# A change to a kernel

A Trainium2 kernel in Tile. Each change is traced through the code before it is run; then its result is given, and at the end why.

## The inputs

From the reference program:

~~~python
D_MODEL = 1024
BATCH = 1
SEQ = 2048
DEPTH = 1
CTX_LEN = 256
GRID_W = 64
N_MIXERS = 4
BRANCH_W = D_MODEL // 2
MIX_W = N_MIXERS * BRANCH_W
HEAD_DIM = 64
N_HEADS_A = BRANCH_W // HEAD_DIM
A_CONV = 4
RG_C = 8.0
B_CONV = 3
C_CONV = 31
POOL_WINDOWS = (2, 4, 8, 16)
POOL_GROUP = BRANCH_W // len(POOL_WINDOWS)
N_IN_SLOTS = 11
IN_W = N_IN_SLOTS * BRANCH_W
RMS_EPS = 1e-6
LN_EPS = 1e-5
kernel_name = "hybrid_parallel_group_flow_backbone"
_drawn_inputs = setup_inputs
def setup_inputs(seed: int = 0) -> dict:
    key = jax.random.key(seed)
    ks = jax.random.split(key, 26)
    f32 = jnp.float32
    nrm = lambda k, shape, s: jax.random.normal(k, shape, f32) * s
    u = jax.random.uniform(ks[12], (DEPTH, 2, BRANCH_W), f32, minval=0.9, maxval=0.999)
    pa = u ** (1.0 / RG_C)
    a_lam = jnp.log(pa) - jnp.log1p(-pa)
    return {
        "x": nrm(ks[0], (BATCH, SEQ, D_MODEL), 1.0),
        "c": nrm(ks[1], (BATCH, D_MODEL), 1.0),
        "ctx": nrm(ks[2], (BATCH, CTX_LEN, D_MODEL), 1.0),
        "c_ctx": nrm(ks[3], (D_MODEL,), 1.0),
        "mod_w": nrm(ks[4], (DEPTH, D_MODEL, 3 * D_MODEL), 0.5 * D_MODEL ** -0.5),
        "mod_b": nrm(ks[5], (DEPTH, 3 * D_MODEL), 0.02),
        "norm_g": 1.0 + nrm(ks[6], (DEPTH, D_MODEL), 0.05),
        "w_in": nrm(ks[7], (DEPTH, D_MODEL, IN_W), D_MODEL ** -0.5),
        "w_out": nrm(ks[8], (DEPTH, MIX_W, D_MODEL), MIX_W ** -0.5),
        "a_conv": nrm(ks[9], (DEPTH, 2, A_CONV, BRANCH_W), A_CONV ** -0.5),
        "a_wr": nrm(ks[10], (DEPTH, 2, N_HEADS_A, HEAD_DIM, HEAD_DIM), HEAD_DIM ** -0.5),
        "a_br": nrm(ks[11], (DEPTH, 2, BRANCH_W), 0.1),
        "a_wi": nrm(ks[13], (DEPTH, 2, N_HEADS_A, HEAD_DIM, HEAD_DIM), HEAD_DIM ** -0.5),
        "a_bi": nrm(ks[14], (DEPTH, 2, BRANCH_W), 0.1),
        "a_lam": a_lam,
        "b_conv": nrm(ks[15], (DEPTH, B_CONV, BRANCH_W), B_CONV ** -0.5),
        "c_conv": nrm(ks[16], (DEPTH, C_CONV, BRANCH_W), C_CONV ** -0.5),
        "c_ln_g": 1.0 + nrm(ks[17], (DEPTH, BRANCH_W), 0.05),
        "c_ln_b": nrm(ks[18], (DEPTH, BRANCH_W), 0.02),
        "c_pw": nrm(ks[19], (DEPTH, BRANCH_W, BRANCH_W), BRANCH_W ** -0.5),
        "c_pw_b": nrm(ks[20], (DEPTH, BRANCH_W), 0.02),
        "d_w": nrm(ks[21], (DEPTH, len(POOL_WINDOWS), POOL_GROUP, POOL_GROUP), POOL_GROUP ** -0.5),
        "d_b": nrm(ks[22], (DEPTH, len(POOL_WINDOWS), POOL_GROUP), 0.02),
        "d_scale": 1.0 + nrm(ks[23], (DEPTH, BRANCH_W), 0.1),
        "final_g": 1.0 + nrm(ks[24], (D_MODEL,), 0.05),
    }
def setup_inputs(seed=0):
    import zlib
    import numpy as np
    out = dict(_drawn_inputs(seed))
    spreads = {}
    factors = {'ctx': 200.0,
     'a_br': 8.0,
     'a_bi': 5.6,
     'c_ln_g': 22.802,
     'c_ln_b': 55.519,
     'c_pw_b': 41.663,
     'd_b': 8.0,
     'd_scale': 6.321,
     'c_ctx': 2.73}
    for name, (base, spread) in spreads.items():
        noise = np.random.default_rng([zlib.crc32(name.encode()), seed]).standard_normal(out[name].shape)
        drawn = base * np.exp(spread * noise) if base else spread * noise
        out[name] = __import__('jax').numpy.asarray(drawn.astype(out[name].dtype))
    for name, factor in factors.items():
        out[name] = (out[name] * factor).astype(out[name].dtype)
    return out
~~~

## The kernel

This version passes the check below. Parts that the changes do not touch are left out, as marked.

~~~python
from contextlib import ExitStack
import concourse.bass as bass
import concourse.tile as tile
from concourse import mybir
from concourse.masks import make_identity
from concourse._compat import with_exitstack
F32 = mybir.dt.float32
F32R = mybir.dt.float32r
AF = mybir.ActivationFunctionType
ALU = mybir.AluOpType
MUL, ADD, SUB = ALU.mult, ALU.add, ALU.subtract
P = 128
T = 2048
D = 1024
TC = 256
W = 512
NK = D // P
NQ = W // P
NB = T // 512
GW = 64
GR = T // GW
WINS = (2, 4, 8, 16)
RG_C = 8.0
RMS_EPS = 1e-6
LN_EPS = 1e-5
R_C, R_CK, R_MODB, R_NG, R_ACONV, R_BR, R_BI, R_LAM, R_BCONV, R_CCONV = 0, 2, 4, 10, 12, 20, 22, 24, 26, 29
R_LNG, R_LNB, R_PWB, R_DB, R_DSC, R_ALL = 60, 61, 62, 63, 64, 65
R_EARLY = 12
URGENT = 1000000
JOBS = (
# ... lines 31 to 33 left out
VA, ZA, BB, BC, BV, ZB, CA, CG, ZC, DV, ZD = range(11)
# ... lines 35 to 39 left out
):
    nc = tc.nc
    PSUM = bass.MemoryType.PSUM
    const = ctx.enter_context(tc.tile_pool(name="const", bufs=1))
    big = ctx.enter_context(tc.tile_pool(name="big", bufs=4))
    mid = ctx.enter_context(tc.tile_pool(name="mid", bufs=3))
    wst_p = ctx.enter_context(tc.tile_pool(name="wst", bufs=2))
    wp = ctx.enter_context(tc.tile_pool(name="wp", bufs=3))
    lru_p = ctx.enter_context(tc.tile_pool(name="lru", bufs=4))
    acc_p = ctx.enter_context(tc.tile_pool(name="acc", bufs=1))
    zp = ctx.enter_context(tc.tile_pool(name="zp", bufs=3))
    bp = ctx.enter_context(tc.tile_pool(name="bp", bufs=2))
    sm = ctx.enter_context(tc.tile_pool(name="sm", bufs=2))
    dram = ctx.enter_context(tc.tile_pool(name="dram", bufs=1, space=bass.MemoryType.DRAM))
    pm = ctx.enter_context(tc.tile_pool(name="pm", bufs=4, space=PSUM))
    pa = ctx.enter_context(tc.tile_pool(name="pa", bufs=2, space=PSUM))
    pg = ctx.enter_context(tc.tile_pool(name="pg", bufs=2, space=PSUM))
    def l4(name, dt=F32, shape=(P, 1024)):
        return lru_p.tile(list(shape), dt, tag="l4", name=name)
    def z2(name, shape=(P, 512)):
        return zp.tile(list(shape), F32, tag="z2", name=name)
    def b2(name):
        return bp.tile([P, 512], F32, tag="b2", name=name)
    def mid_t(name, shape, dt=F32):
        return mid.tile(list(shape), dt, tag="mid", name=name)
    def main_ps(name):
        return pm.tile([P, 512], F32, tag="pm", name=name)
    def aux_ps(name):
        return pa.tile([P, 512], F32, tag="pa", name=name)
    def gate_ps(name):
        return pg.tile([P, 512], F32, tag="pg", name=name)
    def follow(later, earlier, reason):
        dep = mybir.DependencyInfo(mybir.DependencyClass.NoSync, mybir.DependencyReason.DATA)
        tc.add_manual_dep(later.ins, earlier.ins.name, dep, reason=reason)
    def split(hi, lo, src, sub=None):
        nc.scalar.activation(hi, src, AF.Copy)
        (sub or nc.vector).tensor_tensor(lo, src, hi.bitcast(F32), op=SUB)
    rows1 = z2("rows1", shape=(R_EARLY, W))
    for eng, r, n, src in (
        (nc.scalar, R_C, 2, c.rearrange("b (h w) -> (b h) w", w=W)),
        (nc.scalar, R_CK, 2, c_ctx.rearrange("(h w) -> h w", w=W)),
        (nc.gpsimd, R_MODB, 6, mod_b.rearrange("l (h w) -> (l h) w", w=W)),
        (nc.gpsimd, R_NG, 2, norm_g.rearrange("l (h w) -> (l h) w", w=W)),
    ):
        with tc.high_priority(offset=3 * URGENT):
            eng.dma_start(rows1[r : r + n, :], src)
    modw_t = [big.tile([P, NK, D], F32, tag="big", name=f"modw{part}") for part in range(2)]
    def load_modw(kk):
        for part in (1, 0):
            e = part * D + 256 * kk
            nc.sync.dma_start(
                modw_t[part][:, :, 256 * kk : 256 * kk + 256],
                mod_w[0, :, e : e + 256].rearrange("(k p) e -> p k e", p=P),
            )
    xs = [[l4(f"xt{i}") for i in range(4)]]
    def load_x(b):
        for i in range(4):
            nc.sync.dma_start(xs[b][i], x[0, (4 * b + i) * P : (4 * b + i + 1) * P, :])
    with tc.high_priority(offset=2 * URGENT):
# ... lines 99 to 102 left out
    ident = const.tile([P, P], F32, name="ident")
    with tc.high_priority(offset=3 * URGENT):
        make_identity(nc, ident)
    onesm = const.tile([P, P], F32R, name="onesm")
    nc.scalar.activation(onesm, ident, AF.Copy, bias=1.0 / W, scale=0.0)
    fixed = const.tile([P, 4], F32, name="fixed")
# ... lines 109 to 111 left out
    pt = const.tile([P, NQ, R_ALL], F32, name="pt")
    def par(r, q):
        return pt[:, q, r : r + 1]
    def transpose_rows(rows, r0, n):
        ps = aux_ps("pps")
        for q in range(NQ):
            nc.tensor.transpose(ps[:, q * P : q * P + n], rows[:, q * P : (q + 1) * P], ident[:n, :n])
        nc.vector.tensor_copy(pt[:, :, r0 : r0 + n], ps.rearrange("p (q n) -> p q n", n=P)[:, :, :n])
    with tc.high_priority(offset=3 * URGENT):
        transpose_rows(rows1, 0, R_EARLY)
    sc = const.tile([P, NK, 2], F32, name="sc")
    schl = const.tile([P, NK, 4], F32R, name="schl")
    pick = const.tile([4, 2], F32, name="pick")
    nc.vector.tensor_tensor(pick, ident[:4, 0:2], ident[:4, 2:4], op=ADD)
    modw_hl = big.tile([P, 2, 2, NK, 256], F32R, tag="big", name="modwhl")
    gk = const.tile([P, NK], F32, name="gk")
    mb = const.tile([P, 24], F32, name="mb")
    with tc.high_priority(offset=3 * URGENT):
# ... lines 130 to 135 left out
    mod = const.tile([P, 3, NK, 2], F32, name="mod")
    smul = const.tile([P, NK, 2], F32, name="smul")
    def mod_products(which, w, acc):
        nc.vector.tensor_scalar(acc, w(0), sc[:, 0, which : which + 1], None, op0=MUL)
        for k in range(1, NK):
            nc.vector.scalar_tensor_tensor(acc, w(k), sc[:, k, which : which + 1], acc, op0=MUL, op1=ADD)
    def mod_sums(part, e0, n, which, acc):
        ps = aux_ps("modps")
        for e in range(n):
            nc.tensor.matmul(ps[:, 2 * e : 2 * e + 2], lhsT=acc[:, e * P : (e + 1) * P], rhs=ones2, start=True, stop=True)
        m = part * NK + e0
        nc.vector.tensor_tensor(mod[:, part, e0 : e0 + n, which], ps[:, : 2 * n : 2], mb[:, m : m + n], op=ADD)
    def mod_scale(s, which):
        return nc.vector.scalar_tensor_tensor(smul[:, s, which], mod[:, 1, s, which], 1.0, gk[:, s], op0=ADD, op1=MUL)
    mod_end = [None]
    def modulation_pair(kk):
        cols = slice(256 * kk, 256 * kk + 256)
        ps = aux_ps("modps")[:4, :]
# ... lines 154 to 175 left out
        for w in range(2):
            mod_end[0] = mod_scale(slice(2 * kk, 2 * kk + 2), w)
    def mod_tile(part, e, which, acc, ws):
        n = NK // len(ws)
        for i, t in enumerate(ws):
            r, col = i * n * P, part * D + e * P
            nc.sync.dma_start(t, mod_w[0, r : r + n * P, col : col + P].rearrange("(k p) e -> p k e", p=P))
        mod_products(which, lambda k: ws[k // n][:, k % n, :], acc)
    def prepare(xs, which, dst, junk, first=None):
        n = len(xs)
        ss = sm.tile([P, 2, 4], F32, tag="ss", name="ss")
        rs = sm.tile([P, 4], F32, tag="rs", name="rs")
# ... lines 188 to 194 left out
        ss = ss[:, 0, :], ss[:, 1, :]
        nc.vector.tensor_tensor(ss[0][:, :n], ss[0][:, :n], ss[1][:, :n], op=ADD)
        ss = ss[0]
# ... lines 198 to 226 left out
    def prepare_block(b, xs, first=None):
        t = big.tile([P, NK, 2, 512], F32R, tag="big", name=f"hb{b}")
        prepare(
            xs, 0, lambda kk: (t[:, 2 * kk : 2 * kk + 2, 0, :], t[:, 2 * kk : 2 * kk + 2, 1, :]),
            lambda i, u: t[:, 2 * i + u, u, :] if b > 0 else gate_ps("xsq"), first,
        )
        hb.append(t)
    def load_w(slot, q, spare=False, sub=None):
        col = slot * W + q * P
        res = []
        with tc.high_priority(offset=URGENT):
            for hf in range(2):
                ws = wst_p.tile([P, 4, P], F32, tag="wst", name="ws")
                r = hf * 512
                nc.sync.dma_start(ws, w_in[0, r : r + 512, col : col + P].rearrange("(k p) e -> p k e", p=P))
                if spare and hf == 1:
                    both = acc_p.tile([P, 2, 4, P], F32R, tag="acc", name="whl")
                    wh, wl = both[:, 0], both[:, 1]
                else:
                    wh = wp.tile([P, 4, P], F32R, tag="wh", name="wh")
                    wl = wp.tile([P, 4, P], F32R, tag="wl", name="wl")
                split(wh, wl, ws, sub)
                res.append((wh, wl))
        return res
    def passes(w, k):
        wh, wl = w[k // 4]
        return ((wh[:, k % 4, :], 0), (wh[:, k % 4, :], 1), (wl[:, k % 4, :], 0))
    def project(slot, q, evac):
        w = load_w(slot, q)
        for pr in range(2):
            ps = [main_ps(f"ps{slot}_{q}_{2 * pr + u}") for u in range(2)]
            for k in range(NK):
                for n, (wk, part) in enumerate(passes(w, k)):
                    for u in range(2):
                        nc.tensor.matmul(
                            ps[u], lhsT=wk, rhs=hb[2 * pr + u][:, k, part, :],
                            start=(k == 0 and n == 0), stop=(k == NK - 1 and n == 2),
                        )
            with tc.high_priority(offset=URGENT):
                for u in range(2):
                    evac(2 * pr + u, ps[u])
    def project_two(jobs, before=lambda b: None):
        ws = [load_w(slot, q, j == 1, nc.gpsimd if len(hb) == 1 else None) for j, (slot, q, _) in enumerate(jobs)]
        for b in range(NB):
            before(b)
            for j, (slot, q, evac) in enumerate(jobs):
                ps = main_ps(f"ps{slot}_{q}_{b}")
                for k in range(NK):
                    for n, (wk, part) in enumerate(passes(ws[j], k)):
                        nc.tensor.matmul(
                            ps, lhsT=wk, rhs=hb[b][:, k, part, :],
                            start=(k == 0 and n == 0), stop=(k == NK - 1 and n == 2),
                        )
                with tc.high_priority(offset=URGENT):
                    evac(b, ps)
    st = const.tile([P, NQ, 2], F32, name="st")
    lasts = const.tile([P, NQ, 2], F32, name="lasts")
    def gate_weights(q):
        gw = bp.tile([P, 4, P], F32, tag="b2", name="gw")
        nc.gpsimd.memset(gw, 0.0)
        for g, src in enumerate((a_wr, a_wi)):
            for hh in range(2):
                s = slice(hh * 64, hh * 64 + 64)
                nc.sync.dma_start(
                    gw[s, :, s].rearrange("p (n g) o -> p n g o", g=2)[:, :, g, :],
                    src[0, :, 2 * q + hh].rearrange("n i o -> i n o"),
                )
        return gw
    def split_gate_weights(q):
        gh = sm.tile([P, 4, P], F32R, tag="gwh", name="gwh", bufs=1)
        gl = sm.tile([P, 4, P], F32R, tag="gwl", name="gwl", bufs=1)
        split(gh, gl, gate_weights(q))
        return gh, gl
    last_act = [None]
    def lru_block(v, base, n, q, d, gw, init, tile4):
        w0 = R_ACONV + 4 * d
        o = base if d == 0 else base + 3
        xc = tile4("xc")
        nc.vector.tensor_scalar(xc, v[:, o : o + n], par(w0, q), None, op0=MUL)
        for k in range(1, 4):
            nc.vector.scalar_tensor_tensor(xc, v[:, o + k : o + k + n], par(w0 + k, q), xc, op0=MUL, op1=ADD)
        if n == TC:
            terms = ((gw, xc),)
        else:
            xh, xl = tile4("xh", F32R), tile4("xl", F32R)
            split(xh, xl, xc)
            terms = ((gw[0], xh), (gw[0], xl), (gw[1], xh))
        sig = []
        for g, bias in ((1, R_BI + d), (0, R_BR + d)):
            pss = []
            for u in range(0, n, 512):
                m = min(512, n - u)
                ps = gate_ps("gps")[:, :m]
                for i, (w, xx) in enumerate(terms):
                    nc.tensor.matmul(
                        ps, lhsT=w[:, 2 * d + g, :], rhs=xx[:, u : u + m], start=(i == 0), stop=(i == len(terms) - 1)
                    )
                pss.append((u, m, ps))
            dst = tile4("gate")
            for u, m, ps in pss:
                nc.scalar.activation(dst[:, u : u + m], ps, AF.Sigmoid, bias=par(bias, q))
            sig.append(dst)
        ig, r = sig
        a = tile4("a")
        nc.scalar.activation(a, r, AF.Exp, scale=nsp8[:, q, d : d + 1])
        nc.scalar.activation(r, r, AF.Tanh, scale=sp8[:, q, d : d + 1])
        nc.vector.tensor_tensor(ig, ig, xc, op=MUL)
        nc.scalar.activation(xc, a, AF.Square)
        nc.vector.scalar_tensor_tensor(xc, xc, 1.0, r, op0=ADD, op1=MUL)
        last_act[0] = nc.scalar.activation(xc, xc, AF.Sqrt)
        nc.vector.tensor_tensor(ig, ig, xc, op=MUL)
        if d == 0:
            nc.vector.tensor_tensor_scan(xc, a, ig, init, op0=MUL, op1=ADD)
        else:
            nc.vector.tensor_tensor_scan(xc[:, ::-1], a[:, ::-1], ig[:, ::-1], init, op0=MUL, op1=ADD)
        return xc
    def dram_t(name):
        return [dram.tile([P, 1024], F32, name=f"{name}_{pr}", tag=f"{name}_{pr}") for pr in range(2)]
    y_d = {(g, q): dram_t(f"y{g}{q}") for g in "abcd" for q in range(NQ)}
    dv_d = [dram_t(f"dv{q}") for q in range(NQ)]
    u_d = [dram_t(f"u{q}") for q in range(NQ)]
    PARTS = {
        (0, 0): ("a11", "s2", "s3", "s4"), (0, 1): ("a12", "s4"),
        (1, 0): ("s1", "s2", "s3", "s4"), (1, 1): ("a22", "s1", "s2", "s4"),
    }
    cat_d = {
        (name, h): dram.tile([P, 4, 8, P], F32, name=f"cat{name}{h}", tag=f"cat{name}{h}")
        for name in ("a11", "a12", "a22", "s1", "s2", "s3", "s4") for h in range(2)
    }
    begun = set()
    def to_cat(b, ch, y):
        second = ch < 4 or ch >= 12
        j = (ch if ch < 4 else ch - 8) if second else ch - 4
        for name in PARTS[b // 2, int(second)]:
            key = (name, b % 2, j)
            nc.gpsimd.dma_start(
                cat_d[name, b % 2][:, :, j, :], y.rearrange("p (i t) -> p i t", t=P),
                **({"accum_op": ADD} if key in begun else {}),
            )
            begun.add(key)
    def gated(g, q):
        ch = 4 * "abcd".index(g) + q
        def one(b, ps):
            sz = z2("sz")
            nc.scalar.activation(sz, ps, AF.Silu)
            if g == "c":
                nc.gpsimd.dma_start(y_d[g, q][b // 2][:, 512 * (b % 2) : 512 * (b % 2 + 1)], sz)
                return
            yt = z2("yt")
            nc.sync.dma_start(yt, y_d[g, q][b // 2][:, 512 * (b % 2) : 512 * (b % 2 + 1)])
            nc.vector.tensor_tensor(sz, sz, yt, op=MUL)
            to_cat(b, ch, sz)
        return one
    def c_slots(q):
        v = mid_t("vc", (P, T + 30))
        nc.gpsimd.memset(v[:, 0:15], 0.0)
        nc.gpsimd.memset(v[:, T + 15 : T + 30], 0.0)
        def ev_g(b, ps):
            nc.scalar.activation(v[:, 15 + 512 * b : 15 + 512 * (b + 1)], ps, AF.Sigmoid)
        def ev_a(b, ps):
            s = v[:, 15 + 512 * b : 15 + 512 * (b + 1)]
            nc.vector.tensor_tensor(s, ps, s, op=MUL)
        return v, ev_g, ev_a
    def c_conv31(v, q):
        for pr in range(2):
            o = 1024 * pr
            acc = acc_p.tile([P, 1024], F32, tag="acc", name="cacc")
            nc.vector.tensor_scalar(acc, v[:, o : o + 1024], par(R_CCONV, q), None, op0=MUL)
            for k in range(1, 31):
                nc.vector.scalar_tensor_tensor(acc, v[:, o + k : o + k + 1024], par(R_CCONV + k, q), acc, op0=MUL, op1=ADD)
            nc.gpsimd.dma_start(u_d[q][pr], acc)
    def group_c(q):
        v, ev_g, ev_a = c_slots(q)
        project(CG, q, ev_g)
        project(CA, q, ev_a)
        c_conv31(v, q)
    with tc.high_priority(offset=URGENT):
        prepare_block(0, xs[0], modulation_pair)
    def mid_pair():
        xm = [mid_t(f"xm{i}", (P, 2, D)) for i in range(2)]
        return [xm[i // 2][:, i % 2, :] for i in range(4)]
    xs.append(mid_pair())
    load_x(1)
    xs.append([l4(f"xt{i}") for i in range(4)])
    load_x(2)
    xs.append(mid_pair())
    load_x(3)
    def next_block(b):
        if b > 0:
            with tc.high_priority(offset=URGENT):
                prepare_block(b, xs[b])
    v0, ev_g, ev_a = c_slots(0)
    project_two([(CG, 0, ev_g), (CA, 0, ev_a)], next_block)
    rows2 = z2("rows2", shape=(R_ALL - R_EARLY, W))
    for r, n, src in (
        (R_ACONV, 8, a_conv.rearrange("l n k w -> (l n k) w")), (R_BR, 2, a_br.rearrange("l n w -> (l n) w")),
        (R_BI, 2, a_bi.rearrange("l n w -> (l n) w")), (R_LAM, 2, a_lam.rearrange("l n w -> (l n) w")),
# ... lines 424 to 426 left out
    ):
        nc.sync.dma_start(rows2[r - R_EARLY : r - R_EARLY + n, :], src)
    transpose_rows(rows2, R_EARLY, R_ALL - R_EARLY)
    lam = pt[:, :, R_LAM : R_LAM + 2]
    sp8 = const.tile([P, NQ, 2], F32, name="sp8")
    nsp8 = const.tile([P, NQ, 2], F32, name="nsp8")
    softplus = const.tile([P, 3, NQ, 2], F32, name="softplus")
    l1, l2, l3 = (softplus[:, i] for i in range(3))
    nc.scalar.activation(l1, lam, AF.Abs)
    nc.scalar.activation(l1, l1, AF.Exp, scale=-1.0)
    nc.vector.tensor_scalar(l2, l1, 2.0, None, op0=ADD)
    nc.vector.reciprocal(l2, l2)
    nc.vector.tensor_tensor(l1, l1, l2, op=MUL)
    nc.vector.tensor_tensor(l2, l1, l1, op=MUL)
    nc.vector.memset(l3, 1.0 / 19.0)
    for n in (17, 15, 13, 11, 9, 7, 5, 3, 1):
        nc.vector.tensor_tensor(l3, l3, l2, op=MUL)
        nc.vector.tensor_scalar(l3, l3, 1.0 / n, None, op0=ADD)
    nc.vector.tensor_tensor(l3, l3, l1, op=MUL)
    nc.vector.tensor_scalar(l2, lam, -1.0, 0.0, op0=MUL, op1=ALU.max)
    nc.vector.scalar_tensor_tensor(l3, l3, 2.0, l2, op0=MUL, op1=ADD)
    nc.vector.tensor_scalar(sp8, l3, RG_C, None, op0=MUL)
    nc.vector.tensor_scalar(nsp8, l3, -RG_C, None, op0=MUL)
    def context():
        def ctx_tiles():
            t = l4("lctx", shape=(P, 4, TC))
            it = iter(range(4))
            return lambda name: t[:, next(it), :]
        ct = [l4(f"ct{i}") for i in range(2)]
        for i in range(2):
            nc.sync.dma_start(ct[i], ctx_in[0, i * P : (i + 1) * P, :])
        hc = [mid_t(f"hc{i}", (P, 4, 2, TC), F32R) for i in range(2)]
        def dst(kk):
            t = hc[kk // 2][:, 2 * (kk % 2) : 2 * (kk % 2) + 2]
            return t[:, :, 0, :], t[:, :, 1, :]
        with tc.high_priority(offset=URGENT):
            prepare(ct, 1, dst, lambda i, u: gate_ps("xsq"))
        vx = []
        for q in range(NQ):
            w = load_w(VA, q)
            if q % 2 == 0:
                vx.append(l4("vctx", shape=(P, 2, 6 + TC)))
                nc.gpsimd.memset(vx[-1], 0.0)
            ps = aux_ps("psc")[:, :TC]
            for k in range(NK):
                for n, (wk, part) in enumerate(passes(w, k)):
                    nc.tensor.matmul(
                        ps, lhsT=wk, rhs=hc[k // 4][:, k % 4, part, :],
                        start=(k == 0 and n == 0), stop=(k == NK - 1 and n == 2),
                    )
            with tc.high_priority(offset=URGENT):
                nc.scalar.activation(vx[-1][:, q % 2, 3 : 3 + TC], ps, AF.Copy)
        for q in range(NQ):
            gw = gate_weights(q)
            for d in range(2):
                y = lru_block(vx[q // 2][:, q % 2, :], 0, TC, q, d, gw, 0.0, ctx_tiles())
                nc.vector.tensor_copy(st[:, q, d : d + 1], y[:, TC - 1 : TC] if d == 0 else y[:, 0:1])
    def group_a(q):
        v = mid_t("va", (P, T + 6))
        nc.gpsimd.memset(v[:, 0:3], 0.0)
        nc.gpsimd.memset(v[:, T + 3 : T + 6], 0.0)
        def evac(b, ps):
            nc.scalar.activation(v[:, 3 + 512 * b : 3 + 512 * (b + 1)], ps, AF.Copy)
# ... lines 490 to 511 left out
        def ev_c(b, ps):
            nc.scalar.activation(v[:, 1 + 512 * b : 1 + 512 * (b + 1)], ps, AF.Copy)
        def ev_v(b, ps):
            s = v[:, 1 + 512 * b : 1 + 512 * (b + 1)]
            nc.vector.tensor_tensor(s, ps, s, op=MUL)
        def ev_b(b, ps):
            o = 512 * b
            cv = z2("cvb")
            nc.vector.tensor_scalar(cv, v[:, o : o + 512], par(R_BCONV, q), None, op0=MUL)
            for k in (1, 2):
                nc.vector.scalar_tensor_tensor(cv, v[:, o + k : o + k + 512], par(R_BCONV + k, q), cv, op0=MUL, op1=ADD)
            nc.vector.tensor_tensor(cv, ps, cv, op=MUL)
            nc.gpsimd.dma_start(y_d["b", q][b // 2][:, 512 * (b % 2) : 512 * (b % 2 + 1)], cv)
# ... lines 525 to 527 left out
    def group_d(q):
# ... lines 529 to 531 left out
        def evac(b, ps):
            s = slice(512 * b, 512 * (b + 1))
            nc.scalar.activation(gf[:, s], ps, AF.Copy)
            if b % 2 == 1:
                s = slice(512 * (b - 1), 512 * (b + 1))
                nc.gpsimd.dma_start(dv_d[q][b // 2], gf[:, s])
        project(DV, q, evac)
        dw = sm.tile([P, P], F32, tag="dw", name="dw")
        nc.gpsimd.dma_start(dw, d_w[0, q])
        for rows, n in ((False, GW), (True, GR)):
            def along(t):
                return t.rearrange("p r c -> p c r") if rows else t
            t = along(g)
            if h > 1:
                pre = acc_p.tile([P, h - 1, GW] if rows else [P, GR, h - 1], F32, tag="acc", name="pre")
# ... lines 547 to 561 left out
        dbs = sm.tile([P, 1], F32, tag="dbs", name="dbs")
        nc.vector.tensor_tensor(dbs, par(R_DB, q), par(R_DSC, q), op=MUL)
        for b in range(NB):
            o, s = 512 * (b % 2), gf[:, 512 * b : 512 * (b + 1)]
            ic = b2("ic")
            nc.sync.dma_start(ic, inv_cnt[q : q + 1, 512 * b : 512 * (b + 1)].broadcast_to([P, 512]))
            nc.vector.tensor_tensor(s, s, ic, op=MUL)
            dv = b2("dvr")
            nc.sync.dma_start(dv, dv_d[q][b // 2][:, o : o + 512])
            nc.vector.tensor_tensor(s, s, dv, op=SUB)
            ps = gate_ps("dps")
            nc.tensor.matmul(ps, lhsT=dw, rhs=s, start=True, stop=True)
            nc.scalar.activation(s, ps, AF.Identity, bias=dbs, scale=par(R_DSC, q))
            nc.gpsimd.dma_start(y_d["d", q][b // 2][:, o : o + 512], s)
    pw = []
    def finish_c(b):
        if not pw:
            for i in range(NQ):
                ws = wst_p.tile([P, W], F32, tag="wst", name="pws")
                load = nc.scalar.dma_start(ws, c_pw[0, i * P : (i + 1) * P, :])
                follow(load, last_act[0], "the tiles of the recurrence are free after its last block")
                t = l4("pw", F32R, (P, 2, W))
                nc.scalar.activation(t[:, 0, :], ws, AF.Copy)
                nc.vector.tensor_tensor(t[:, 1, :], ws, t[:, 0, :].bitcast(F32), op=SUB)
                pw.append(t)
        if True:
            o = 512 * (b % 2)
            u = mid_t("uc", (P, NQ, 512))
            uf = u.rearrange("p q t -> p (q t)")
            for q in range(NQ):
                nc.sync.dma_start(u[:, q, :], u_d[q][b // 2][:, o : o + 512])
            def column_mean(name, src, t):
                nc.vector.tensor_tensor(t[:, :1024], src[:, :1024], src[:, 1024:], op=ADD)
                nc.vector.tensor_tensor(t[:, :512], t[:, :512], t[:, 512:1024], op=ADD)
                hl = acc_p.tile([P, 2, 512], F32R, tag="acc", name="hl")
                split(hl[:, 0, :], hl[:, 1, :], t[:, :512])
                ps = aux_ps(name)
                for i in range(2):
                    nc.tensor.matmul(ps, lhsT=onesm, rhs=hl[:, i, :], start=(i == 0), stop=(i == 1))
                return ps
            s = mid_t("us", (P, T))
            mu = column_mean("mups", uf, s)
            for q in range(NQ):
                nc.vector.tensor_tensor(u[:, q, :], u[:, q, :], mu, op=SUB)
            nc.scalar.activation(s, uf, AF.Square)
            var = column_mean("varps", s, s)
            rs = s[:, :512]
# ... lines 609 to 615 left out
            for q in range(NQ):
                split(hi[:, q, :], lo[:, q, :], u[:, q, :])
            for e in range(NQ):
                ps = aux_ps("pwps")
                es = slice(e * P, (e + 1) * P)
                for q in range(NQ):
                    for n, (w, a) in enumerate(((0, hi), (0, lo), (1, hi))):
                        nc.tensor.matmul(
                            ps, lhsT=pw[q][:, w, es], rhs=a[:, q, :], start=(q == 0 and n == 0), stop=(q == NQ - 1 and n == 2)
                        )
                y, zt = u[:, e, :], b2("zt")
                nc.sync.dma_start(zt, y_d["c", e][b // 2][:, o : o + 512])
                nc.scalar.activation(y, ps, AF.Identity, bias=par(R_PWB, e))
                nc.vector.tensor_tensor(y, y, zt, op=MUL)
                to_cat(b, 8 + e, y)
    def gate_mod(e):
        acc = sm.tile([P, P], F32, tag="macc", name="macc", bufs=1)
        mod_tile(2, e, 0, acc, [b2("mws").rearrange("p (k e) -> p k e", e=P) for _ in range(2)])
        mod_sums(2, e, 1, 0, acc)
    Z = {"a": ZA, "b": ZB, "c": ZC, "d": ZD}
    def z(g, q):
        project(Z[g], q, gated(g, q))
    run = {
        "A": group_a, "B": group_b, "C": group_c, "D": group_d, "F": finish_c, "G": gate_mod,
        "X": lambda _: context(), "Y": lambda _: c_conv31(v0, 0),
    }
    todo = JOBS.split()
    for job in todo:
        q = int(job[1])
        if job[0] in "abcd":
            z(job[0], q)
        else:
            run[job[0]](q)
    gps = aux_ps("gateT")
    gcol = sm.tile([P, NK], F32, tag="gcol", name="gcol", bufs=1)
    nc.vector.tensor_copy(gcol, mod[:, 2, :, 0])
    nc.tensor.transpose(gps[:NK, :P], gcol, ident)
    grow = sm.tile([NK, P], F32, tag="grow", name="grow", bufs=1)
    nc.vector.tensor_copy(grow, gps[:NK, :P])
    gd = dram.tile([NK, P], F32, name="gd", tag="gd")
    nc.sync.dma_start(gd, grow)
    project_two([(ZD, 3, gated("d", 3)), (ZA, 3, gated("a", 3))])
    def w_rows(second, k):
        ch = (k if k < 4 else 8 + k) if second else 4 + k
        return slice(ch * P, (ch + 1) * P)
    TERMS = {
        1: ("a11", ((0, 0),)),
        7: ("s3", ((1, 1), (0, 1))),
        2: ("a12", ((1, 0),)),
        6: ("s2", ((1, 1), (0, 1), (0, 0))),
        4: ("a22", ((1, 1), (0, 1), (0, 0), (1, 0))),
        5: ("s1", ((0, 1), (0, 0))),
        3: ("s4", ((1, 1),)),
    }
    SIGN = {7: (SUB,), 6: (SUB, ADD), 4: (SUB, ADD, SUB), 5: (SUB,)}
    hs = [slice(512 * u, 512 * (u + 1)) for u in range(2)]
    gate = acc_p.tile([P, D], F32, tag="acc", name="gaterow")
    nc.sync.dma_start(gate, gd.rearrange("k p -> (k p)").unsqueeze(0).broadcast_to([P, D]))
    def right(i):
        t = big.tile([P, NK, 2, 512], F32R, tag="big", name=f"wo{i}")
        for k in range(NK):
            blocks = []
            for n, (r, c) in enumerate(TERMS[i][1]):
                if n == 0:
                    ws = wst_p.tile([P, 512], F32, tag="wst", name="wos")
                elif n == 2:
                    ws = wp.tile([P, 512], F32, tag="wl", name="wot")
                else:
                    ws = wp.tile([P, 512], F32, tag="wh", name="wot")
                nc.sync.dma_start(ws, w_out[0, w_rows(r, k), hs[c]])
                blocks.append(ws)
            for op, ws in zip(SIGN.get(i, ()), blocks[1:]):
                nc.vector.tensor_tensor(blocks[0], blocks[0], ws, op=op)
            if i == 3:
                nc.vector.tensor_tensor(blocks[0], blocks[0], gate[:, hs[1]], op=MUL)
            split(t[:, k, 0, :], t[:, k, 1, :], blocks[0])
        return t
    ORDER = (1, 7, 2, 6, 4, 5, 3)
    ys = []
    with tc.high_priority(offset=URGENT):
        wo = right(ORDER[0])
    fg = l4("fg")
    nc.sync.dma_start(fg, final_g.unsqueeze(0).broadcast_to([P, D]))
    ys = [big.tile([P, 2, NK, 512], F32, tag="big", name=f"ys{u}") for u in range(2)]
    ya, yb, y11, y21 = (ys[u // 2][:, u % 2] for u in range(4))
    sst = const.tile([P, 2, 8, 2], F32, name="oss")
    ss = [[sst[:, r, p] for p in range(8)] for r in range(2)]
    def residual(y, r, p, u, gated_already=False):
        xt = z2("xo")
        nc.sync.dma_start(xt, x[0, (8 * r + p) * P : (8 * r + p + 1) * P, hs[u]])
        if not gated_already:
            nc.vector.tensor_tensor(y, y, gate[:, hs[u]], op=MUL)
        return nc.vector.tensor_tensor(y, y, xt, op=ADD)
    def squares(y, r, p, u):
        junk = b2("sq")
        nc.scalar.activation(junk, y, AF.Square, accum_out=ss[r][p][:, u : u + 1])
    def finish_row(r, p, y0, y1):
        rs = sm.tile([P, 1], F32, tag="ors", name="ors")
        s = ss[r][p]
        nc.vector.tensor_tensor(s[:, 0:1], s[:, 0:1], s[:, 1:2], op=ADD)
        nc.scalar.activation(rs, s[:, 0:1], AF.Sqrt, bias=eps_rms, scale=1.0 / D)
        nc.vector.reciprocal(rs, rs)
        for u, y in enumerate((y0, y1)):
            nc.vector.scalar_tensor_tensor(y, y, rs, fg[:, hs[u]], op0=MUL, op1=MUL)
            nc.sync.dma_start(out[0, (8 * r + p) * P : (8 * r + p + 1) * P, hs[u]], y)
    for n, i in enumerate(ORDER):
        name = TERMS[i][0]
        nxt = right(ORDER[n + 1]) if n + 1 < len(ORDER) else None
        for p in range(8):
            at = l4("at", shape=(P, 8, P))
            nc.sync.dma_start(at, cat_d[name, p // 4][:, p % 4])
            hl = mid_t("ahl", (P, 2, 8, P), F32R)
            with tc.high_priority(offset=URGENT):
                split(hl[:, 0], hl[:, 1], at)
            ps = main_ps(f"q{i}_{p}")
            for k in range(NK):
                for m, (a, w) in enumerate(((0, 0), (0, 1), (1, 0))):
                    nc.tensor.matmul(
                        ps, lhsT=hl[:, a, k, :], rhs=wo[:, k, w, :], start=(k == 0 and m == 0), stop=(k == NK - 1 and m == 2)
                    )
            va_, vb_, v11, v21 = ya[:, p], yb[:, p], y11[:, p], y21[:, p]
            with tc.high_priority(offset=URGENT):
                if i == 1:
                    nc.scalar.activation(va_, ps, AF.Copy)
                elif i == 7:
                    nc.vector.tensor_tensor(vb_, va_, ps, op=ADD)
                elif i == 2:
                    nc.vector.tensor_tensor(v11, va_, ps, op=ADD)
                elif i == 6:
                    nc.vector.tensor_tensor(va_, va_, ps, op=SUB)
                    nc.vector.tensor_tensor(vb_, vb_, ps, op=SUB)
                elif i == 4:
                    nc.vector.scalar_tensor_tensor(v21, vb_, -1.0, ps, op0=MUL, op1=SUB)
                elif i == 5:
                    nc.vector.tensor_tensor(vb_, ps, vb_, op=SUB)
                    nc.vector.tensor_tensor(va_, va_, ps, op=SUB)
                else:
                    nc.vector.tensor_tensor(va_, va_, ps, op=ADD)
            if i == 2:
                residual(v11, 0, p, 0)
                squares(v11, 0, p, 0)
            elif i == 4:
                residual(v21, 1, p, 0)
                squares(v21, 1, p, 0)
            elif i == 5:
                residual(vb_, 1, p, 1)
                squares(vb_, 1, p, 1)
                finish_row(1, p, v21, vb_)
                residual(va_, 0, p, 1)
            elif i == 3:
                with tc.high_priority(offset=URGENT):
                    squares(va_, 0, p, 1)
                    finish_row(0, p, v11, va_)
        wo = nxt
_INS = ["x", "c", "ctx", "c_ctx", "mod_w", "mod_b", "norm_g", "w_in", "w_out", "a_conv", "a_wr", "a_br", "a_wi",
        "a_bi", "a_lam", "b_conv", "c_conv", "c_ln_g", "c_ln_b", "c_pw", "c_pw_b", "d_w", "d_b", "d_scale", "final_g"]
_OUTS = [((1, T, D), "float32")]
def _inverse_counts():
    import numpy as np
    r, cidx = np.arange(GR), np.arange(GW)
    res = np.zeros((len(WINS), T), np.float32)
    for i, w in enumerate(WINS):
        nr = np.clip(r + w // 2, 0, GR) - np.clip(r - w // 2, 0, GR)
        ncl = np.clip(cidx + w // 2, 0, GW) - np.clip(cidx - w // 2, 0, GW)
        res[i] = (1.0 / (nr[:, None] * ncl[None, :])).reshape(-1)
    return res
def kernel(**inputs):
    import numpy as _np
# ... lines 784 to 786 left out
    from concourse.bass_utils import run_bass_kernel_spmd as _run
    nc = _bacc.Bacc("TRN2", target_bir_lowering=False, num_devices=1)
    arrays, args = {}, []
    named = [(n, _np.ascontiguousarray(inputs[n])) for n in _INS] + [("inv_cnt", _inverse_counts())]
    for name, a in named:
        arrays[f"in_{name}_dram"] = a
        args.append(nc.dram_tensor(f"in_{name}_dram", a.shape, _mybir.dt.from_np(a.dtype), kind="ExternalInput").ap())
    for i, (shape, dtype) in enumerate(_OUTS):
        dt = _mybir.dt.from_np(_np.dtype(dtype))
        args.append(nc.dram_tensor(f"out_{i}_dram", shape, dt, kind="ExternalOutput").ap())
    with _tile.TileContext(nc, schedule_with_timeline_sim=True) as tc:
        flow_backbone_kernel(tc, *args)
    r = _run(nc, [arrays], core_ids=[0])
    got = tuple(r.results[0][f"out_{i}_dram"] for i in range(len(_OUTS)))
    return got[0]
~~~

## The check

Each version is built for the chip and then run in the instruction-level simulator with its race detector on. The run must end, and the outputs must be finite and agree with the reference within bounds. A version can fail by a data race, a semaphore race, a deadlock, NaN or inf, wrong values, a read of memory that it has not written, or a refusal by the build. The simulator fills memory that was never written with NaN and refuses most reads of bytes that still belong to an earlier tile. Tile gives a tile its slot at its first write; tiles of one tag take their slots in the order in which the code first writes them, while other ready work may be reordered; a deadlock over slots is found when the kernel is built. The race detector takes semaphore waits and drains, with what follows from them, as order. Queue order serves between TensorE's matmuls and transposes, except in the row-tile case below; on another engine it does not order a compute instruction's write after an earlier compute instruction's read, whatever the distance. It also counts as data races, when nothing orders them, two engines on one PSUM bank and 32-partition quadrant, reads included; two matmuls from different row tiles of one tiling mode into one bank and quadrant; and two Pool instructions in which different Q7 cores both read or both write the same 16 partitions, the cores being counted from each operand's start partition. A wait on an engine's compute instruction covers its earlier compute instructions. Most reads of SBUF or PSUM bytes last written under another tensor's name are refused, padding included.

## Change 1, to the kernel above

~~~diff
--- before.py
+++ after.py
@@ -345,25 +345,11 @@
     y_d = {(g, q): dram_t(f"y{g}{q}") for g in "abcd" for q in range(NQ)}
     dv_d = [dram_t(f"dv{q}") for q in range(NQ)]
     u_d = [dram_t(f"u{q}") for q in range(NQ)]
-    PARTS = {
-        (0, 0): ("a11", "s2", "s3", "s4"), (0, 1): ("a12", "s4"),
-        (1, 0): ("s1", "s2", "s3", "s4"), (1, 1): ("a22", "s1", "s2", "s4"),
-    }
-    cat_d = {
-        (name, h): dram.tile([P, 4, 8, P], F32, name=f"cat{name}{h}", tag=f"cat{name}{h}")
-        for name in ("a11", "a12", "a22", "s1", "s2", "s3", "s4") for h in range(2)
-    }
-    begun = set()
+    first_d = [dram.tile([P, 4, 8, P], F32, name=f"first{b}", tag=f"first{b}") for b in range(NB)]
+    second_d = [dram.tile([P, 4, 8, P], F32, name=f"second{b}", tag=f"second{b}") for b in range(NB)]
     def to_cat(b, ch, y):
-        second = ch < 4 or ch >= 12
-        j = (ch if ch < 4 else ch - 8) if second else ch - 4
-        for name in PARTS[b // 2, int(second)]:
-            key = (name, b % 2, j)
-            nc.gpsimd.dma_start(
-                cat_d[name, b % 2][:, :, j, :], y.rearrange("p (i t) -> p i t", t=P),
-                **({"accum_op": ADD} if key in begun else {}),
-            )
-            begun.add(key)
+        dst = first_d[b][:, :, ch - 4] if 4 <= ch < 12 else second_d[b][:, :, ch if ch < 4 else ch - 8]
+        nc.gpsimd.dma_start(dst, y.rearrange("p (i t) -> p i t", t=P))
     def gated(g, q):
         ch = 4 * "abcd".index(g) + q
         def one(b, ps):
@@ -655,117 +641,141 @@
     gd = dram.tile([NK, P], F32, name="gd", tag="gd")
     nc.sync.dma_start(gd, grow)
     project_two([(ZD, 3, gated("d", 3)), (ZA, 3, gated("a", 3))])
-    def w_rows(second, k):
-        ch = (k if k < 4 else 8 + k) if second else 4 + k
-        return slice(ch * P, (ch + 1) * P)
-    TERMS = {
-        1: ("a11", ((0, 0),)),
-        7: ("s3", ((1, 1), (0, 1))),
-        2: ("a12", ((1, 0),)),
-        6: ("s2", ((1, 1), (0, 1), (0, 0))),
-        4: ("a22", ((1, 1), (0, 1), (0, 0), (1, 0))),
-        5: ("s1", ((0, 1), (0, 0))),
-        3: ("s4", ((1, 1),)),
-    }
-    SIGN = {7: (SUB,), 6: (SUB, ADD), 4: (SUB, ADD, SUB), 5: (SUB,)}
     hs = [slice(512 * u, 512 * (u + 1)) for u in range(2)]
     gate = acc_p.tile([P, D], F32, tag="acc", name="gaterow")
     nc.sync.dma_start(gate, gd.rearrange("k p -> (k p)").unsqueeze(0).broadcast_to([P, D]))
+    t_d = {i: dram.tile([P, NK, 512], F32, name=f"t{i}", tag=f"t{i}") for i in (1, 2)}
+    s_d = {i: dram.tile([P, 8, D], F32, name=f"s{i}", tag=f"s{i}") for i in (1, 2, 4)}
+    def w_block(r, c):
+        def rows(k):
+            ch = (k if k < 4 else 8 + k) if r else 4 + k
+            return w_out[0, ch * P : (ch + 1) * P, hs[c]]
+        return rows
+    def t_block(i):
+        return lambda k: t_d[i][:, k, :]
+    RIGHT = {
+        1: (w_block(0, 0), ()),
+        2: (w_block(1, 0), ()),
+        6: (w_block(0, 0), ((SUB, w_block(0, 1), 1), (ADD, w_block(1, 1), 2))),
+        7: (w_block(1, 1), ((SUB, w_block(0, 1), None),)),
+        4: (t_block(2), ((SUB, w_block(1, 0), None),)),
+        5: (t_block(1), ()),
+        3: (w_block(1, 1), ()),
+    }
     def right(i):
         t = big.tile([P, NK, 2, 512], F32R, tag="big", name=f"wo{i}")
+        src, steps = RIGHT[i]
+        def one(k):
+            ws = wst_p.tile([P, 512], F32, tag="wst", name="wos")
+            nc.sync.dma_start(ws, src(k))
+            for op, other, keep in steps:
+                wt = wp.tile([P, 512], F32, tag="wh", name="wot")
+                nc.sync.dma_start(wt, other(k))
+                nc.vector.tensor_tensor(ws, ws, wt, op=op)
+                if keep is not None:
+                    nc.gpsimd.dma_start(t_d[keep][:, k, :], ws)
+            split(t[:, k, 0, :], t[:, k, 1, :], ws)
+        return t, one
+    def left(name, p):
+        b, t = divmod(p, 2)
+        if name[0] == "s":
+            return s_d[int(name[1])][:, p, :]
+        src = (first_d if name[2] == "1" else second_d)[b]
+        return src[:, t + (2 if name[1] == "2" else 0)].rearrange("p k t -> p (k t)")
+    def load_left(name, p):
+        t = l4(name)
+        nc.sync.dma_start(t, left(name, p))
+        return t
+    def sum_left(names, p, keep=None):
+        x, y = (load_left(n, p) for n in names)
+        nc.vector.tensor_tensor(x, x, y, op=ADD)
+        if keep is not None:
+            nc.gpsimd.dma_start(s_d[keep][:, p, :], x)
+        return x
+    with tc.high_priority(offset=URGENT):
+        wo, one = right(1)
         for k in range(NK):
-            blocks = []
-            for n, (r, c) in enumerate(TERMS[i][1]):
-                if n == 0:
-                    ws = wst_p.tile([P, 512], F32, tag="wst", name="wos")
-                elif n == 2:
-                    ws = wp.tile([P, 512], F32, tag="wl", name="wot")
-                else:
-                    ws = wp.tile([P, 512], F32, tag="wh", name="wot")
-                nc.sync.dma_start(ws, w_out[0, w_rows(r, k), hs[c]])
-                blocks.append(ws)
-            for op, ws in zip(SIGN.get(i, ()), blocks[1:]):
-                nc.vector.tensor_tensor(blocks[0], blocks[0], ws, op=op)
-            if i == 3:
-                nc.vector.tensor_tensor(blocks[0], blocks[0], gate[:, hs[1]], op=MUL)
-            split(t[:, k, 0, :], t[:, k, 1, :], blocks[0])
-        return t
-    ORDER = (1, 7, 2, 6, 4, 5, 3)
-    ys = []
-    with tc.high_priority(offset=URGENT):
-        wo = right(ORDER[0])
+            one(k)
     fg = l4("fg")
     nc.sync.dma_start(fg, final_g.unsqueeze(0).broadcast_to([P, D]))
-    ys = [big.tile([P, 2, NK, 512], F32, tag="big", name=f"ys{u}") for u in range(2)]
-    ya, yb, y11, y21 = (ys[u // 2][:, u % 2] for u in range(4))
+    ya, y11 = (big.tile([P, 2, 8, 512], F32, tag="big", name="ys0")[:, u] for u in range(2))
     sst = const.tile([P, 2, 8, 2], F32, name="oss")
-    ss = [[sst[:, r, p] for p in range(8)] for r in range(2)]
-    def residual(y, r, p, u, gated_already=False):
+    def rows_of(r, p):
+        i = 4 * (p // 2) + 2 * r + p % 2
+        return slice(i * P, (i + 1) * P)
+    def residual(y, src, r, p, u):
         xt = z2("xo")
-        nc.sync.dma_start(xt, x[0, (8 * r + p) * P : (8 * r + p + 1) * P, hs[u]])
-        if not gated_already:
-            nc.vector.tensor_tensor(y, y, gate[:, hs[u]], op=MUL)
-        return nc.vector.tensor_tensor(y, y, xt, op=ADD)
-    def squares(y, r, p, u):
+        nc.sync.dma_start(xt, x[0, rows_of(r, p), hs[u]])
+        nc.vector.tensor_tensor(y, src, gate[:, hs[u]], op=MUL)
+        nc.vector.tensor_tensor(y, y, xt, op=ADD)
         junk = b2("sq")
-        nc.scalar.activation(junk, y, AF.Square, accum_out=ss[r][p][:, u : u + 1])
+        nc.scalar.activation(junk, y, AF.Square, accum_out=sst[:, r, p, u : u + 1])
     def finish_row(r, p, y0, y1):
         rs = sm.tile([P, 1], F32, tag="ors", name="ors")
-        s = ss[r][p]
+        s = sst[:, r, p]
         nc.vector.tensor_tensor(s[:, 0:1], s[:, 0:1], s[:, 1:2], op=ADD)
         nc.scalar.activation(rs, s[:, 0:1], AF.Sqrt, bias=eps_rms, scale=1.0 / D)
         nc.vector.reciprocal(rs, rs)
         for u, y in enumerate((y0, y1)):
             nc.vector.scalar_tensor_tensor(y, y, rs, fg[:, hs[u]], op0=MUL, op1=MUL)
-            nc.sync.dma_start(out[0, (8 * r + p) * P : (8 * r + p + 1) * P, hs[u]], y)
+            nc.sync.dma_start(out[0, rows_of(r, p), hs[u]], y)
+    ORDER = (1, 2, 6, 7, 4, 5, 3)
+    LEFT = {1: "a11", 2: "a12", 4: "a22", 5: "s1", 3: "s4"}
+    TILES = (4, 5, 0, 1, 6, 7, 2, 3)
+    banks = {}
     for n, i in enumerate(ORDER):
-        name = TERMS[i][0]
-        nxt = right(ORDER[n + 1]) if n + 1 < len(ORDER) else None
-        for p in range(8):
-            at = l4("at", shape=(P, 8, P))
-            nc.sync.dma_start(at, cat_d[name, p // 4][:, p % 4])
+        if i == 7:
+            yb, y21 = (big.tile([P, 2, 8, 512], F32, tag="big", name="ys1")[:, u] for u in range(2))
+        nxt = None
+        for m, p in enumerate(TILES):
+            if n + 1 < len(ORDER):
+                if m == 0:
+                    nxt, one = right(ORDER[n + 1])
+                one(m)
+            if m % 2 == 1 and i in (1, 2):
+                sum_left(("a21", "a22"), TILES[m // 2 + (4 if i == 2 else 0)], 1)
+            if m % 2 == 1 and i in (4, 5):
+                sum_left(("s2", "a12"), TILES[m // 2 + (4 if i == 5 else 0)], 4)
+            if i == 6:
+                at = sum_left(("s1", "a11"), p, 2)
+            elif i == 7:
+                at = sum_left(("a11", "a21"), p)
+            else:
+                at = load_left(LEFT[i], p)
             hl = mid_t("ahl", (P, 2, 8, P), F32R)
             with tc.high_priority(offset=URGENT):
-                split(hl[:, 0], hl[:, 1], at)
-            ps = main_ps(f"q{i}_{p}")
+                split(hl[:, 0].rearrange("p k t -> p (k t)"), hl[:, 1].rearrange("p k t -> p (k t)"), at)
+            if i not in (2, 3):
+                banks[p] = (main_ps if p < 4 else aux_ps if p < 6 else gate_ps)(f"q{i}_{p}")
+            ps = banks[p]
             for k in range(NK):
-                for m, (a, w) in enumerate(((0, 0), (0, 1), (1, 0))):
+                for e, (a, w) in enumerate(((0, 0), (0, 1), (1, 0))):
                     nc.tensor.matmul(
-                        ps, lhsT=hl[:, a, k, :], rhs=wo[:, k, w, :], start=(k == 0 and m == 0), stop=(k == NK - 1 and m == 2)
+                        ps, lhsT=hl[:, a, k, :], rhs=wo[:, k, w, :],
+                        start=(i not in (2, 3) and k == 0 and e == 0), stop=(k == NK - 1 and e == 2),
                     )
-            va_, vb_, v11, v21 = ya[:, p], yb[:, p], y11[:, p], y21[:, p]
+            va_, v11 = ya[:, p], y11[:, p]
             with tc.high_priority(offset=URGENT):
                 if i == 1:
                     nc.scalar.activation(va_, ps, AF.Copy)
-                elif i == 7:
-                    nc.vector.tensor_tensor(vb_, va_, ps, op=ADD)
                 elif i == 2:
-                    nc.vector.tensor_tensor(v11, va_, ps, op=ADD)
+                    residual(v11, ps, 0, p, 0)
                 elif i == 6:
                     nc.vector.tensor_tensor(va_, va_, ps, op=SUB)
-                    nc.vector.tensor_tensor(vb_, vb_, ps, op=SUB)
-                elif i == 4:
-                    nc.vector.scalar_tensor_tensor(v21, vb_, -1.0, ps, op0=MUL, op1=SUB)
-                elif i == 5:
-                    nc.vector.tensor_tensor(vb_, ps, vb_, op=SUB)
-                    nc.vector.tensor_tensor(va_, va_, ps, op=SUB)
+                elif i == 7:
+                    nc.vector.tensor_tensor(yb[:, p], va_, ps, op=ADD)
+                elif i in (4, 5):
+                    y = y21[:, p] if i == 4 else yb[:, p]
+                    nc.vector.scalar_tensor_tensor(y, yb[:, p], -1.0, ps, op0=MUL, op1=SUB)
                 else:
                     nc.vector.tensor_tensor(va_, va_, ps, op=ADD)
-            if i == 2:
-                residual(v11, 0, p, 0)
-                squares(v11, 0, p, 0)
-            elif i == 4:
-                residual(v21, 1, p, 0)
-                squares(v21, 1, p, 0)
+                    residual(va_, va_, 0, p, 1)
+                    finish_row(0, p, v11, va_)
+            if i == 4:
+                residual(y21[:, p], y21[:, p], 1, p, 0)
             elif i == 5:
-                residual(vb_, 1, p, 1)
-                squares(vb_, 1, p, 1)
-                finish_row(1, p, v21, vb_)
-                residual(va_, 0, p, 1)
-            elif i == 3:
-                with tc.high_priority(offset=URGENT):
-                    squares(va_, 0, p, 1)
-                    finish_row(0, p, v11, va_)
+                residual(yb[:, p], yb[:, p], 1, p, 1)
+                finish_row(1, p, y21[:, p], yb[:, p])
         wo = nxt
 _INS = ["x", "c", "ctx", "c_ctx", "mod_w", "mod_b", "norm_g", "w_in", "w_out", "a_conv", "a_wr", "a_br", "a_wi",
         "a_bi", "a_lam", "b_conv", "c_conv", "c_ln_g", "c_ln_b", "c_pw", "c_pw_b", "d_w", "d_b", "d_scale", "final_g"]
~~~

### Trace

1. Hunks in order.
 - `PARTS`, `cat_d` and `begun` go. `first_d[b]` and `second_d[b]` come in DRAM, 4 each of [P,4,8,P]. `to_cat` now makes one plain Pool-queue store.
 - `TERMS` and `SIGN` go. `t_d` (1, 2) and `s_d` (1, 2, 4) come in DRAM, with `RIGHT`.
 - `right` returns a big tile and a per-k filler `one`. It uses tags wst and wh.
 - `left`, `load_left` and `sum_left` load [P,1024] l4 tiles.
 - `ya, y11` and later `yb, y21` come from generator expressions over `big.tile(...)`. `residual` and `finish_row` are recast, and `rows_of` comes in.
 - The product loop has order 1,2,6,7,4,5,3 and tile order 4,5,0,1,6,7,2,3. `banks` spreads over pm 4, pa 2 and pg 2. Products 2 and 3 run with start False.

2. Indexing of the new DRAM tiles. For ch 4..11, `first_d[b][:, :, ch - 4]` gives j 0..7. For ch 0..3, j is 0..3, and for ch 12..15 it is 4..7. The rearranged y is [P,4,P], and so is the destination. All 16 channels are produced by groups a, b, c and d over b 0..3. `left("a21", 5)` has b=2, t=1 and so takes `first_d[2][:, 3]`, [P,8,P] flattened to 1024. `rows_of(1, 5)` gives i = 4*2+2+1 = 11, which is block 2, tile 3. These match. `w_block(1, c)` maps k=4 to row chunk 12, which matches second j=4.

3. Is the algebra right? Write A and B for the blocks.
 - Product 6 is (A21+A22+A11)(B11-B12+B22), and va = P1-P6.
 - Adding P7 = (A11+A21)(B22-B12) gives yb = -A21·B11 - A22(B11-B12+B22).
 - y21 = -yb-P4 with right T2-B21 gives A21·B11+A22·B21.
 - yb = -yb-P5 with (A21+A22)(B11-B12) gives A21·B12+A22·B22.
 - va + P5 + (s2+A12)B22 = A11·B12+A12·B22.
 - PSUM of products 1+2 is C11.
 All four are right. The gate is now applied in `residual` for each output exactly once.

4. Are `s_d` and `t_d` written before they are read? At i=1, m=1,3,5,7 gives s1 for tiles 4,5,0,1. At i=2 it gives 6,7,2,3. All eight precede i=6. s2 is written at i=6 for all p and read at i=4 and i=5. s4 is filled at i=4 and i=5 and read at i=3. T1 and T2 are kept by `one` of product 6, and are read by the fills of products 5 and 4. Every writer is a tracked tile access, so the stores are waited for.

5. PSUM. Products 1, 6, 7, 4 and 5 each take 8 fresh banks. Products 2 and 3 continue in the banks of 1 and 5. The first matmul of product 1 in each bank has start True, which per the Trainium skill's PSUM page clears that bank's has_written bits. Later matmuls without it add. No other group opens in those banks between. The scalar or vector read of a bank between products 1 and 2 is a tracked same-tile access. For operands, `residual(v11, ps, ...)` has one PSUM input with `gate` in SBUF, and the scalar_tensor_tensor has yb in SBUF and ps in PSUM. Both are legal.

6. l4 slots. `fg` holds one of 4. `sum_left` needs 2, and y is freed by the add. Trip 1 of i=6 takes x, y, and the next x. The next y then waits only on the first add, and that wait ends. wst has 2: one ws per k, freed after split. The wh tag has 3 and holds at most one wt per step. Nothing cycles here.

7. big slots: bufs=4. How many tiles does the changed code create? In `ya, y11 = (big.tile([P, 2, 8, 512], ...)[:, u] for u in range(2))` the call stands in the element expression, so Python evaluates it at u=0 and again at u=1. That makes two tiles, with `ya` half 0 of the first (A) and `y11` half 1 of the second (B). The removed code indexed a list of two tiles made once each. `yb, y21 = (big.tile(...)[:, u] for u in range(2))` likewise makes C and D. Each is 2*8*512*4 = 32768 bytes, a whole slot.

8. Walk the big tag in first-write order.
 - wo1.
 - At i=1, m=0: wo2, then A by `nc.scalar.activation(va_, ps, AF.Copy)`.
 - At i=2: wo6 takes the fourth slot. B, by `residual(v11, ps, 0, p, 0)`, takes wo1's slot once product 1 is done.
 - At i=6: wo7 takes wo2's slot. Live: A, B, wo6, wo7.
 - At i=7: wo4 takes wo6's slot. C, by `tensor_tensor(yb[:, p], va_, ps)`, finds A, B, wo7, wo4.

9. Does C block at once? The eight products of i=7 have eight banks, all emptied by the i=6 SUBs, so their matmuls finish without C. wo7 is then freed and C takes its slot. Live: A, B, C, wo4. This stage only stalls.

10. At i=4, wo5 needs a slot. The eight matmuls of product 4 go into banks emptied after C, and then wo4 frees and wo5 takes it. Live: A, B, C, wo5. Next comes D, first written by `y = y21[:, p] if i == 4 ...`. Who can free a slot?
 - A is read and written at i=3.
 - B is read in `finish_row(0, p, v11, va_)` at i=3.
 - C is read at i=5.
 - wo5 is read by product 5's matmuls. Those need fresh banks, and all eight are held by product 4 until its evacuations into D.
 So D waits on wo5, wo5 on the matmuls of i=5, those on a PSUM bank, and the bank on D.

11. Could another order of D and wo5 avoid it? During i=5, A and B are pending for i=3, C is an input of `scalar_tensor_tensor(y, yb[:, p], -1.0, ps, ...)`, and D is pending for `finish_row(1, p, y21[:, p], yb[:, p])`, which follows product 5. Product 5 needs wo5 too. That is five live tiles in four slots for any order, so no priority or timing changes it.

12. The remaining hazards are small. The `ws` store to `t_d` followed by the in-place ADD is a tracked write after read. `sst[:, r, p]` keeps its shape. The left-out lines of the partly omitted functions do not touch this phase, as the product loop is printed whole.

13. Weighing: the algebra, PSUM accumulation and DRAM staging close. The slot cycle on tag "big" from step 10 is certain on every schedule and is met while the kernel is built, before any value is computed. The forecast is a deadlock over slots.

Verdict before the run: it deadlocks (chance of passing: 4 in 100).

### Result

The version deadlocked.

~~~text
DeadlockException: Deadlock detected!
Tile xo_10246 (needed by I-10247, InstDMACopy from kernel.py::708) is waiting for a slot of tag 'z2' of pool 'zp' (bufs=3); all of that tag's slots are held by xo_10111, xo_10158, xo_10199.
Tile ys1_9745 (needed by I-10110, InstTensorScalarPtr from kernel.py::769) is waiting for a slot of tag 'big' of pool 'big' (bufs=4); all of that tag's slots are held by wo5_10075, ys0_8698, ys0_8699, ys1_9744.
Tile q5_4_10438 (needed by I-10439, InstMatmult from kernel.py::753) is waiting for a slot of tag 'pa' of pool 'pa' (bufs=2); all of that tag's slots are held by q4_4_10085, q4_5_10132.
Tile q5_0_10542 (needed by I-10543, InstMatmult from kernel.py::753) is waiting for a slot of tag 'pm' of pool 'pm' (bufs=4); all of that tag's slots are held by q4_0_10173, q4_1_10220, q4_2_10349, q4_3_10396.
Tile ahl_10594 (needed by I-10595, InstActivation from kernel.py::75) is waiting for a slot of tag 'mid' of pool 'mid' (bufs=3); all of that tag's slots are held by ahl_10435, ahl_10490, ahl_10539.
Tile a12_10692 (needed by I-10693, InstDMACopy from kernel.py::687) is waiting for a slot of tag 'l4' of pool 'lru' (bufs=4); all of that tag's slots are held by fg_8696, s1_10592, s1_10641, s2_10690.
Tile wos_10533 (needed by I-10534, InstDMACopy from kernel.py::670) is waiting for a slot of tag 'wst' of pool 'wst' (bufs=2); all of that tag's slots are held by wos_10429, wos_10478.
If the tiles on a line above must be live at the same time, raise bufs= for their tag or give some of them another tag.
  line 807, in kernel: with _tile.TileContext(nc, schedule_with_timeline_sim=True) as tc:
~~~

## Trying a fix

Steps 7 to 11 found this. The two-tile generators explain ys0_8698, ys0_8699 and ys1_9744 holding three slots beside wo5_10075, so ys1_9745 waits; q5_4_10438 waits behind q4_4_10085 and q4_5_10132. Each pair must share one `big.tile`, which is what the halves `[:, u]` were cut for.

~~~diff
--- before.py
+++ after.py
@@ -699,5 +699,6 @@
     fg = l4("fg")
     nc.sync.dma_start(fg, final_g.unsqueeze(0).broadcast_to([P, D]))
-    ya, y11 = (big.tile([P, 2, 8, 512], F32, tag="big", name="ys0")[:, u] for u in range(2))
+    ys0 = big.tile([P, 2, 8, 512], F32, tag="big", name="ys0")
+    ya, y11 = ys0[:, 0], ys0[:, 1]
     sst = const.tile([P, 2, 8, 2], F32, name="oss")
     def rows_of(r, p):
@@ -726,5 +727,6 @@
     for n, i in enumerate(ORDER):
         if i == 7:
-            yb, y21 = (big.tile([P, 2, 8, 512], F32, tag="big", name="ys1")[:, u] for u in range(2))
+            ys1 = big.tile([P, 2, 8, 512], F32, tag="big", name="ys1")
+            yb, y21 = ys1[:, 0], ys1[:, 1]
         nxt = None
         for m, p in enumerate(TILES):
~~~

Two accumulator tiles now stand beside the current and next right-hand tiles: four live tiles for four slots. In product 7, `ys1` waits only for `wo6`, whose matmuls need no later tile, and in product 4 `y21` needs no new slot. Space does not grow. The remaining risk lies behind the deadlock: products 2 and 3 resume a stopped PSUM group, and values and races of the new product loop were never run. Passing is likely. Chance of passing: 86 in 100.

The patched version stopped with an error in the simulator.

~~~text
RuntimeError: I-9023: start=False matmul into q1_4_8710 outside an open accumulation group in that PSUM bank (none started, already stopped, or the data belongs to another group): missing start=True?
~~~

### A second try, on top of the first

The first fault is gone: the kernel built and ran into product 2, where a second fault hidden by the deadlock shows. Product 1 starts `q1_4_8710` (TILES begins with p=4) and closes it at k=7, e=2 through `stop=(k == NK - 1 and e == 2)`. Product 2 reuses `banks[4]`, and `start=(i not in (2, 3) ...)` gives I-9023 start=False in that stopped group. Product 3 repeats the slip on product 5's banks. This repair gives every matmul an open group. Withholding the stop would leave product 1's copy and product 5's evacuation reading an open group, which no run here shows to be accepted. Fresh banks with their own start avoid that; `va_` already keeps product 1 and can take product 5.

~~~diff
--- before.py
+++ after.py
@@ -724,5 +724,4 @@
     LEFT = {1: "a11", 2: "a12", 4: "a22", 5: "s1", 3: "s4"}
     TILES = (4, 5, 0, 1, 6, 7, 2, 3)
-    banks = {}
     for n, i in enumerate(ORDER):
         if i == 7:
@@ -748,12 +747,10 @@
             with tc.high_priority(offset=URGENT):
                 split(hl[:, 0].rearrange("p k t -> p (k t)"), hl[:, 1].rearrange("p k t -> p (k t)"), at)
-            if i not in (2, 3):
-                banks[p] = (main_ps if p < 4 else aux_ps if p < 6 else gate_ps)(f"q{i}_{p}")
-            ps = banks[p]
+            ps = (main_ps if p < 4 else aux_ps if p < 6 else gate_ps)(f"q{i}_{p}")
             for k in range(NK):
                 for e, (a, w) in enumerate(((0, 0), (0, 1), (1, 0))):
                     nc.tensor.matmul(
                         ps, lhsT=hl[:, a, k, :], rhs=wo[:, k, w, :],
-                        start=(i not in (2, 3) and k == 0 and e == 0), stop=(k == NK - 1 and e == 2),
+                        start=(k == 0 and e == 0), stop=(k == NK - 1 and e == 2),
                     )
             va_, v11 = ya[:, p], y11[:, p]
@@ -762,5 +759,6 @@
                     nc.scalar.activation(va_, ps, AF.Copy)
                 elif i == 2:
-                    residual(v11, ps, 0, p, 0)
+                    nc.vector.tensor_tensor(v11, va_, ps, op=ADD)
+                    residual(v11, v11, 0, p, 0)
                 elif i == 6:
                     nc.vector.tensor_tensor(va_, va_, ps, op=SUB)
@@ -770,4 +768,6 @@
                     y = y21[:, p] if i == 4 else yb[:, p]
                     nc.vector.scalar_tensor_tensor(y, yb[:, p], -1.0, ps, op0=MUL, op1=SUB)
+                    if i == 5:
+                        nc.vector.tensor_tensor(va_, va_, ps, op=ADD)
                 else:
                     nc.vector.tensor_tensor(va_, va_, ps, op=ADD)
~~~

Each product now opens and closes its own group, so no start=False matmul meets a stopped one. The sums stay the same: `v11` is product 1 plus product 2, and `va_` gathers 1-6+5 before product 3. Each bank is freed by evacuations into `ys0` or `ys1`, so the four big slots still suffice. Every added operation has one PSUM input. What remains is a wrong value or race in products 2 to 3, not yet run; passing is likely. Chance of passing: 88 in 100.

The patched version passed the check.

The first run confirms that sharing each pair's tile ends the deadlock, since the version then ran into the simulator. The second run passed, though not on a chip, so both faults are cured for the check. The patch gives up the accumulation of products 1+2 and 5+3 in PSUM; the DRAM staging and tile order stay. No run tested product 3's start alone, or a withheld stop.

## Why change 1 failed

Python evaluates the call in a generator's element expression once per `u`, and a tile takes its slot at its first write, as the check states, and keeps it to its last use, as the deadlock bears out. Before the change, a list of two tiles was built once and indexed by `u // 2`, so two accumulators and two `wo` tiles fitted the four slots.

The second rule comes from the simulator's refusal: as this kernel writes its matmuls, one with start False must fall inside an open accumulation group, and `stop` closes it. Before the change each product took its own bank, began with its own start, and its result was copied by the Scalar engine (product 1) or summed by the Vector engine (the others). By the Trainium skill's PSUM page the last-matmul flag leaves the written-bits set on trn2, so the hardware would be expected to add there; only the check objects to that second fault, and the patch cures it for the check.

On a chip. The build stops while the instructions are being ordered, so no program exists and nothing reaches a chip.

The trace in hindsight. The forecast of a deadlock over slots was right. Step 7 decided it, by evaluating the tile call once per `u`, and steps 10 and 11 followed it to the holders the message prints. The holder `ys1_9744` also bears out step 9: C was placed.

Step 5, and with it the PSUM part of step 13, does not hold for the check. It followed the start flags and the written-bits but not the `stop` that ends products 1 and 5; the first try's run refused a start=False matmul of product 2 after it. The algebra of step 3 is borne out by the patched version's outputs, with the two sums now made in SBUF rather than in PSUM.

To carry over. When a change rewrites how tiles of a nearly full tag are made, count how often each `pool.tile` call is evaluated, generator expressions included, and then count the tiles live at once at each stage against `bufs`. When an accumulation is carried on across products, follow `stop` as well as `start`.
